# A change to a kernel

A Trainium2 kernel in Tile for eight cores. Each change is traced through the code before it is run; then its result is given, and at the end why.

## The inputs

From the reference program:

~~~python
D_MODEL = 1024
BATCH = 1
SEQ = 256
DEPTH = 2
GRID_W = 64
CTX_LEN = 256
HEAD_DIM = 64
ROPE_THETA = 10000.0
EPS = 1e-6
NEG_INF = -1e30
Q_BLOCK = 128
POOL_GROUPS = 4
POOL_GROUP_DIM = 64
POOL_DIM = POOL_GROUPS * POOL_GROUP_DIM
POOL_WINDOWS = (2, 4, 8, 16)
B_Q_HEADS = 12
B_KV_HEADS = 4
D_IN_EVEN = POOL_DIM + (B_Q_HEADS + 2 * B_KV_HEADS) * HEAD_DIM
D_MIX_EVEN = POOL_DIM + B_Q_HEADS * HEAD_DIM
C_Q_HEADS = 16
C_KV_HEADS = 4
WINDOW = 128
D_IN_ODD = (C_Q_HEADS + 2 * C_KV_HEADS) * HEAD_DIM
D_MIX_ODD = C_Q_HEADS * HEAD_DIM
PEER_HEADS = 8
PEER_NKEYS = 128
PEER_N_EXPERTS = PEER_NKEYS * PEER_NKEYS
PEER_DKEY = 256
PEER_TOPK = 16
PEER_CHUNK = 128
N_EVEN = (DEPTH + 1) // 2
N_ODD = DEPTH // 2
kernel_name = "hybrid_pool_gqa_swa_peer_dit"
_drawn_inputs = setup_float32
def setup_float32(seed: int = 0) -> dict:
    key = jax.random.key(0)
    ks = jax.random.split(key, 24)
    D = D_MODEL
    nrm = jax.random.normal
    f32 = jnp.float32
    return {
        "x": nrm(ks[0], (BATCH, SEQ, D), f32),
        "c": nrm(ks[1], (BATCH, D), f32),
        "ctx": nrm(ks[2], (BATCH, CTX_LEN, D), f32),
        "c_ctx": nrm(ks[3], (D,), f32),
        "ada_w": nrm(ks[4], (DEPTH, D, 6 * D), f32) * (0.5 * D ** -0.5),
        "ada_b": nrm(ks[5], (DEPTH, 6 * D), f32) * 0.02,
        "norm1_g": 1.0 + 0.05 * nrm(ks[6], (DEPTH, D), f32),
        "norm2_g": 1.0 + 0.05 * nrm(ks[7], (DEPTH, D), f32),
        "final_g": 1.0 + 0.05 * nrm(ks[8], (D,), f32),
        "e_w_in": nrm(ks[9], (N_EVEN, D, D_IN_EVEN), f32) * D ** -0.5,
        "e_q_norm_g": 1.0 + 0.05 * nrm(ks[10], (N_EVEN, HEAD_DIM), f32),
        "e_k_norm_g": 1.0 + 0.05 * nrm(ks[11], (N_EVEN, HEAD_DIM), f32),
        "e_pool_w": nrm(ks[12], (N_EVEN, POOL_GROUPS, POOL_GROUP_DIM, POOL_GROUP_DIM), f32) * POOL_GROUP_DIM ** -0.5,
        "e_pool_scale": 1.0 + 0.1 * nrm(ks[13], (N_EVEN, POOL_DIM), f32),
        "e_w_out": nrm(ks[14], (N_EVEN, D_MIX_EVEN, D), f32) * D_MIX_EVEN ** -0.5,
        "o_w_in": nrm(ks[15], (N_ODD, D, D_IN_ODD), f32) * D ** -0.5,
        "o_sink": nrm(ks[16], (N_ODD, C_Q_HEADS), f32) * 0.5,
        "o_w_out": nrm(ks[17], (N_ODD, D_MIX_ODD, D), f32) * D_MIX_ODD ** -0.5,
        "p_w_q": nrm(ks[18], (DEPTH, D, PEER_HEADS * PEER_DKEY), f32) * D ** -0.5,
        "p_keys1": nrm(ks[19], (DEPTH, PEER_NKEYS, PEER_DKEY // 2), f32) * (PEER_DKEY // 2) ** -0.5,
        "p_keys2": nrm(ks[20], (DEPTH, PEER_NKEYS, PEER_DKEY // 2), f32) * (PEER_DKEY // 2) ** -0.5,
        "p_u": nrm(ks[21], (DEPTH, PEER_N_EXPERTS, D), f32) * D ** -0.5,
        "p_v": nrm(ks[22], (DEPTH, PEER_N_EXPERTS, D), f32),
    }
def setup_float32(seed=0):
    import zlib
    import numpy as np
    out = dict(_drawn_inputs(seed))
    spreads = {}
    factors = {'e_q_norm_g': 3.848, 'e_k_norm_g': 4.708, 'o_sink': 32.169}
    for name, (base, spread) in spreads.items():
        noise = np.random.default_rng([zlib.crc32(name.encode()), seed]).standard_normal(out[name].shape)
        drawn = base * np.exp(spread * noise) if base else spread * noise
        out[name] = jnp.asarray(drawn.astype(out[name].dtype))
    for name, factor in factors.items():
        out[name] = (out[name] * factor).astype(out[name].dtype)
    return out
def setup_inputs():
    return {k: jnp.asarray(v).astype(jnp.bfloat16) for k, v in setup_float32(0).items()}
~~~

## The kernel

This version passes the check below. Parts that the changes do not touch are left out, as marked.

~~~python
import numpy as np
import ml_dtypes
from concourse import bass, mybir
F32 = mybir.dt.float32
F16 = mybir.dt.float16
BF = mybir.dt.bfloat16
U32 = mybir.dt.uint32
ALU = mybir.AluOpType
ACTF = mybir.ActivationFunctionType
AX = mybir.AxisListType
GROUPS = [list(range(8))]
ALL8 = ("core_a", "core_b", "hbm")
EPS = 1e-6
def input_shard_spec():
    return {
        "x": (None, ALL8, None),
        "ctx": (None, ALL8, None),
        "ada_w": (None, None, ALL8),
        "ada_b": (None, ALL8),
        "p_w_q": (None, None, ALL8),
        "p_u": (None, ALL8, None),
        "p_v": (None, ALL8, None),
    }
def _tables():
# ... lines 25 to 63 left out
    sel = np.tile(np.eye(16), (8, 1))
# ... lines 65 to 69 left out
    packi = np.tile(packi[None], (128, 1))
    return rope, perm, bones, pool, mask, onehot, sel, packi
def kernel(tc, ins, outs):
    nc = tc.nc
    V, S, T, G, SP = nc.vector, nc.scalar, nc.tensor, nc.gpsimd, nc.sync
    rope_n, perm_n, bones_n, pool_n, mask_n, onehot_n, sel_n, packi_n = _tables()
    bfn = ml_dtypes.bfloat16
    rope_d = nc.inline_tensor(rope_n.reshape(8, 128, 64), name="rope_c")
# ... lines 78 to 85 left out
    with ExitStack() as es:
        pool = es.enter_context(tc.tile_pool(name="sb", bufs=1))
        E_ = mybir.EngineType
        es.enter_context(tc.manual_schedule(engines={E_.PE, E_.Activation, E_.DVE, E_.SP}))
        psp = es.enter_context(tc.tile_pool(name="ps", bufs=8, space=bass.MemoryType.PSUM))
        def ps(shape, dt=F32):
            return psp.tile(shape, dt, name="bank", tag="bank")
        def sb(shape, dt, name, bufs=None, tag=None):
            return pool.tile(shape, dt, name=name, tag=tag or name, bufs=bufs or 1)
        def t4(shape, dt, name):
            return sb(shape, dt, name, tag="t4", bufs=8)
        def t2(shape, dt, name):
            return sb(shape, dt, name, tag="t2", bufs=8)
        def warm(n):
            j = ps([128, 256])
            for _ in range(n):
                T.matmul(j[:], identb, bfc[:], start=True, stop=True)
        def bc(ap, axis, n):
            a = ap.unsqueeze(axis)
            shp = list(a.shape)
            shp[axis] = n
            return a.to_broadcast(shp)
        def gate(dma, on):
            tc.add_manual_dep(dma.ins, on.ins.name,
                              mybir.DependencyInfo(mybir.DependencyClass.Sync, mybir.DependencyReason.DATA),
                              reason="pace the prefetch")
        def gather(*sets):
            outs_ = [o for _, os_ in sets for o in os_]
            with tc.collective(replica_groups=GROUPS, shared_outs=[o[:] for o in outs_], sems=len(sets)) as cc:
                tots = []
                for sem, (pairs, _) in zip(cc.sems, sets):
                    tot = 0
                    for kind, o, i, pat in pairs:
                        tot += cc.remote_dma_broadcast_einops(o, i, remote_sem=sem, **{kind: pat})
                    tots.append(tot)
                for sem, tot, (_, os_) in zip(cc.sems, tots, sets):
                    cc.wait_inc(sem, tot, acquire=[o[:] for o in os_])
        NATLOG = "natural_log_exp_and_others"
        cvec = sb([128, 2, 8], BF, "cvec")
        bfc = sb([128, 256], BF, "bfc")
        xin = t2([64, 1024], BF, "xin")
        def load_ada(l, on=None, small=None):
            t = sb([128, 8, 768], BF, f"ada{l}", tag="ab"[l] + "16")
            src = ins["ada_w"][l].rearrange("(p k) n -> p k n", k=8)
# ... lines 130 to 153 left out
        w_in = ins["e_w_in"][0].rearrange("(c p) n -> p c n", p=128)
        wk = sb([128, 8, 256], BF, "wk0", tag="w4", bufs=3)
        SP.dma_start(out=wk[:], in_=w_in[:, :, 1024:1280])
# ... lines 157 to 169 left out
        def ada_mm(p, w, j, k0_, k1_):
            for k in range(k0_, k1_):
                mm = T.matmul(p[:, j, :], w[:, k, 128 * j:128 * j + 128], silh[:, k, :], start=k == k0_, stop=k == k1_ - 1)
            return mm
        def ada_bias(l, src):
            own = sb([128, 6, 2], F32, f"mown{l}")
            return own, V.tensor_tensor(own[:], src[:], bc(vT[:, 32 + 6 * l:38 + 6 * l], 2, 2), ALU.add)
        def ada_send(l, own):
            al = sb([128, 8, 12], F32, f"mall{l}")
            gather(([("repeat", al[:], own[:].rearrange("p j s -> p (j s)"), "R p f -> S p R f")], [al]))
            return al
        def ada_mods(l, al):
            m = al[:].rearrange("p r (j s) -> p (r j) s", s=2).rearrange("p (m c) s -> p m c s", m=6)
            a1 = sb([128, 8, 2], F32, f"a1_{l}")
            a2 = sb([128, 8, 2], F32, f"a2_{l}")
            for a, mi, gi in ((a1, 1, 8 * l), (a2, 4, 16 + 8 * l)):
                V.scalar_tensor_tensor(a[:], m[:, mi], 1.0, bc(vT[:, gi:gi + 8], 2, 2), ALU.add, ALU.mult)
            return dict(sh1=m[:, 0], a1=a1[:], g1=m[:, 2], sh2=m[:, 3], a2=a2[:], g2=m[:, 5])
        def row_scale(sq, nt):
            p = ps([128, 64])
            for c in range(8):
                T.matmul(p[:, 0:nt], onesb, sq[:, c, 0:nt], start=c == 0, stop=c == 7)
            ln = sb([128, 64], F32, "nln")
            S.activation(ln[:, 0:nt], p[:, 0:nt], ACTF.Ln, bias=eps[:], scale=1.0 / 1024)
            rs = sb([128, 64], F32, "nrs")
            S.activation(rs[:, 0:nt], ln[:, 0:nt], ACTF.Exp, scale=-0.5)
            return rs
        def stats(t0, t1):
            sq = t2([128, 8, 64], BF, "nsq")
            S.activation(sq[:, :, 0:t1 - t0], xT[:, :, t0:t1], ACTF.Square)
            return row_scale(sq, t1 - t0)
# ... lines 201 to 223 left out
        V.tensor_tensor(mown[:], adap[3][:], mown[:], ALU.add)
        for h in range(2):
            SP.dma_start(out=vecsB[h:h + 1, :].rearrange("a (b d) -> a b d", b=2),
                         in_=(ins["e_q_norm_g"], ins["e_k_norm_g"])[h][:, :].unsqueeze(1).to_broadcast([1, 2, 64]))
        SP.dma_start(out=vecsB[2:4, :], in_=ins["e_pool_scale"][:, :].rearrange("l (c p) -> (l c) p", p=128))
        SP.dma_start(out=vecsB[4:12, :], in_=ins["final_g"][:].rearrange("(c p) -> c p", p=128))
        f32c = sb([128, 256], F32, "f32c")
        SP.dma_start(out=f32c[:], in_=f32c_d[:, :])
        permf, bonesf = f32c[:, 0:128], f32c[:, 128:256]
        pid = SP.partition_id()
        ropec = sb([128, 2, 32], F32, "ropec")
        SP.dma_start(out=ropec[:], in_=rope_d[bass.ds(pid, 1), :, :].rearrange("o p (a t) -> (o p) a t", a=2))
        wq = sb([128, 8, 768], BF, "wq0", tag="b16")
        for gp in range(2):
            for h in range(2):
                gate(SP.dma_start(out=wq[:, 4 * h:4 * h + 4, 384 * gp:384 * gp + 384],
                                  in_=w_in[:, 4 * h:4 * h + 4, 256 + 384 * gp:640 + 384 * gp]), own0)
        wu = sb([128, 8, 256], BF, "wu0", tag="w4", bufs=3)
        SP.dma_start(out=wu[:], in_=w_in[:, :, 0:256])
        wv = sb([128, 8, 256], BF, "wv0", tag="w4", bufs=3)
        al0 = ada_send(0, mown)
        def sv_(ap, nt):
            return ap.rearrange("p c (s t) -> p c s t", s=nt // 32)
        def norm_begin(a, b, nt, name):
            return dict(a=a, b=b, nt=nt, xa=t2([128, 8, 64], F32, "xa"), sq=t2([128, 8, 64], BF, "nsq"),
                        h=sb([128, 8, nt], F16, name, tag="hT"))
        def norm_part(n, t0, t1, fold=True):
            S.activation(n["sq"][:, :, t0:t1], xT[:, :, t0:t1], ACTF.Square)
            for s_ in range(t0 // 32, (t1 + 31) // 32):
                c0, c1 = max(t0, 32 * s_), min(t1, 32 * s_ + 32)
                V.tensor_tensor(n["xa"][:, :, c0:c1], xT[:, :, c0:c1], bc(n["a"][:, :, s_], 2, c1 - c0), ALU.mult)
        def norm_all(n, cs):
            nt = n["nt"]
            S.activation(n["sq"][:, cs, 0:nt], xT[:, cs, 0:nt], ACTF.Square)
            V.tensor_tensor(sv_(n["xa"][:, cs, 0:nt], nt), sv_(xT[:, cs, 0:nt], nt), bc(n["a"][:, cs, 0:nt // 32], 3, 32), ALU.mult)
        def norm_end(n, filler=lambda: None):
            nt, ns, xa, h, b = n["nt"], n["nt"] // 32, n["xa"], n["h"], n["b"]
            rs = row_scale(n["sq"], nt)
            extra = filler()
            for c0 in (0, 4):
                cs = slice(c0, c0 + 4)
                V.tensor_tensor(xa[:, cs, 0:nt], xa[:, cs, 0:nt], bc(rs[:, 0:nt], 1, 4), ALU.mult)
                n["last"] = V.tensor_tensor(sv_(h[:, cs], nt), sv_(xa[:, cs, 0:nt], nt), bc(b[:, cs, 0:ns], 3, 32), ALU.add)
            return h, extra
        def rope_begin(src, nch):
            p = ps([128, nch, 32])
            T.matmul(p[:], permf, src, start=True, stop=True)
            ra = t2([128, 10, 32], F32, "rope1")
            V.tensor_tensor(ra[:, 0:nch], src, bc(ropec[:, 0], 1, nch), ALU.mult)
            return p, ra
        def rope_mid(p, nch):
            rb = t2([128, 10, 32], F32, "rope2")
            V.tensor_tensor(rb[:, 0:nch], p[:], bc(ropec[:, 1], 1, nch), ALU.mult)
            return rb
        def rope_end(p, ra, nch, dst):
            rb = rope_mid(p, nch)
            return V.tensor_tensor(dst, ra[:, 0:nch], rb[:, 0:nch], ALU.add)
        def rope_apply(src, nch, dst):
            return rope_end(*rope_begin(src, nch), nch, dst)
        def load_u(l):
            raw = sb([128, 16, 1024], BF, f"rawU{l}", tag="big", bufs=2)
            UT = sb([128, 16, 8, 128], BF, f"UT{l}", tag="big", bufs=2)
            return raw, UT
        def load_u_piece(l, raw, k, on=None):
            d = SP.dma_start(out=raw[:, 2 * k:2 * k + 2, :],
                             in_=ins["p_u"][l, 256 * k:256 * k + 256, :].rearrange("(e p) d -> p e d", p=128))
            if on is not None:
                gate(d, on)
        def tr_pe(raw, e):
            up = ps([128, 8, 128], BF)
            for c in range(8):
                T.transpose(up[:, c, :], raw[:, e, 128 * c:128 * c + 128], identb)
            return up
        def tr_ev(UT, e, up, act):
            (S.copy if act else V.tensor_copy)(UT[:, e], up[:])
        def transpose_u(raw, UT, e, act):
            tr_ev(UT, e, tr_pe(raw, e), act)
        def load_v(l, on, k0_=0, k1_=8, Vt=None):
            if Vt is None:
                Vt = sb([128, 16, 1024], BF, f"Vt{l}", tag="big", bufs=2)
            for k in range(k0_, k1_):
                d = SP.dma_start(out=Vt[:, 2 * k:2 * k + 2, :],
                                 in_=ins["p_v"][l, 256 * k:256 * k + 256, :].rearrange("(e p) d -> p e d", p=128))
                gate(d, on)
            return Vt
        def load_pq(l, on=None):
            pwq = sb([128, 8, 256], BF, f"pwq{l}", tag="w4", bufs=3)
            kin = sb([128, 2, 128], BF, f"kin{l}", tag="kin")
            for d in (SP.dma_start(out=pwq[:], in_=ins["p_w_q"][l].rearrange("(c p) n -> p c n", p=128)),
                      SP.dma_start(out=kin[:, 0, :], in_=ins["p_keys1"][l]),
                      SP.dma_start(out=kin[:, 1, :], in_=ins["p_keys2"][l])):
                if on is not None:
                    gate(d, on)
            return pwq, kin
        def prep_keys(l, kin):
            kp = ps([128, 2, 128], BF)
            for h in range(2):
                T.transpose(kp[:, h, :], kin[:, h, :], identb)
            kT = sb([128, 2, 128], BF, f"kT{l}")
            V.tensor_copy(kT[:], kp[:])
            return kT
        def exchange_kv(kt, nv, cols):
            kv = t4([128, 8, 2, 64], F16, "kall")
            uvall = t4([128, 4, 512], F16, "uvall")
            gather(([("repeat", kv[:].rearrange("p r g t -> p r (g t)"), kt, "R p f -> S p R f")], [kv]))
            def send_v():
                gather(([("repeat", uvall[:, q, cols], nv[16 * q:16 * q + 16, :], "R p f -> S (R p) f") for q in range(4)], [uvall]))
            return kv, uvall, send_v
        def keyview(kall, par, gp, q0, q1):
            return kall[64 * par:64 * par + 64, :, gp, 16 * q0:16 * q1].rearrange("p r (q t) -> p q r t", t=16)
        mixT = sb([128, 8, 64], F16, "mixT")
        def out_proj(w, nt, g1, n, filler, ev):
            ns = nt // 32
            yps = []
            for c0 in (0, 4):
                yp = ps([128, 4, nt])
                for c in range(4):
                    for k in range(8):
                        T.matmul(yp[:, c, :], w[:, k, 128 * (c0 + c):128 * (c0 + c) + 128], mixT[:, k, 0:nt], start=k == 0, stop=k == 7)
                yps.append(yp)
            ups = filler()
            for c0 in (0, 4):
                yp = yps[c0 // 4]
                cs = slice(c0, c0 + 4)
                ty = t2([128, 4, 64], F32, "ty")
                V.tensor_tensor(sv_(ty[:, :, 0:nt], nt), sv_(yp[:], nt), bc(g1[:, cs, 0:ns], 3, 32), ALU.mult)
                V.tensor_tensor(xT[:, cs, 0:nt], xT[:, cs, 0:nt], ty[:, :, 0:nt], ALU.add)
                norm_all(n, cs)
                ev(c0, ups)
        def peer(l, NT, pwq, kT, UT, h2T, g2, hooks):
            C = NT // 16
            run = lambda k: hooks[k]() if k in hooks else None
            run2 = lambda k, x: hooks[k](x) if k in hooks else None
            h2 = [sb([128, 8, 4, NT], F16, "h2" + x, tag="h2" + x) for x in "ab"]
            gather(*[([("repeat", h2[i][:].rearrange("p r c t -> p r (c t)"), h2T[:, 4 * i:4 * i + 4, :].rearrange("p c t -> p (c t)"),
                        "R p f -> S p R f")], [h2[i]]) for i in range(2)])
            qT = t2([128, 2, C, 8, 16], F16, "qT")
            qps = [ps([128, 8, NT]) for _ in range(2)]
            for i in range(2):
                for h in range(2):
                    for c in range(4):
                        mm = T.matmul(qps[h][:], pwq[:, 4 * i + c, 128 * h:128 * h + 128], h2[i][:, :, c, :],
                                       start=i + c == 0, stop=i * c == 3)
                        qmm = mm if i + h + c == 0 else qmm
            late = hooks["late"]
            trA = [(e, hooks["tr"](e)) for e in late[:C // 2]]
            for h in range(2):
                qv = qps[h][:].rearrange("p r (c t) -> p c r t", t=16)
                if h:
                    S.copy(qT[:, h], qv)
                else:
                    V.tensor_copy(qT[:, h], qv)
            hooks["qmm"](qmm)
            for e, up in trA:
                tr_ev(UT, e, up, True)
            spk = t4([128, C, 2, 128], U32, "spk")
            for h in range(2):
                scp = ps([128, C, 128])
                for c in range(C):
                    T.matmul(scp[:, c, :], qT[:, h, c], kT[:, h, :], start=True, stop=True)
                V.scalar_tensor_tensor(spk[:, :, h, :], scp[:].bitcast(U32), 0xFFFFFF80, bc(iota1, 1, C), ALU.bitwise_and, ALU.bitwise_or)
            for e in late[C // 2:]:
                tr_ev(UT, e, hooks["tr"](e), True)
            A = sb([128, C, 16, 8, 16], F16, f"A{l}", tag="a16")
            def dense_pe(e):
                ap_ = ps([128, 8, NT])
                for c in range(8):
                    T.matmul(ap_[:], UT[:, e, c, :], h2[c // 4][:, :, c % 4, :], start=c == 0, stop=c == 7)
                return ap_
            def dense_act(e, ap_):
                S.activation(A[:, :, e], ap_[:].rearrange("p r (c t) -> p c r t", t=16), ACTF.Gelu)
            def dense(e):
                dense_act(e, dense_pe(e))
            n0, n1, ahead = (5, 7, (10, 12, 14, 15)) if C == 4 else (5, 7, (11, 16))
            aps = []
            for e in range(n0):
                aps.append(dense_pe(e))
                if C == 4:
                    dense_act(e, aps[e])
                run(("dense", e))
            v = sb([128, C, 2, 16], F32, "v16")
            spf = spk[:].bitcast(F32)
            for c, h in [(c, h) for h in range(2) for c in range(0, C, 2)]:
                tmps = [sb([128, 128], F32, "mrt", bufs=2) for _ in range(2)]
                for i in range(2):
                    V.max(v[:, c + i, h, 0:8], spf[:, c + i, h, :])
                for i in range(2):
                    V.match_replace(tmps[i][:], v[:, c + i, h, 0:8], spf[:, c + i, h, :], -3.0e38)
                for i in range(2):
                    V.max(v[:, c + i, h, 8:16], tmps[i][:])
# ... lines 414 to 429 left out
            L = sb([128, C, 48], F16, "L")
# ... lines 431 to 440 left out
            V.tensor_scalar(eu[:], v[:].bitcast(U32), 0x7F, None, ALU.bitwise_and)
            ex = (t4 if C == 4 else t2)([128, C, 2, 16, 16], F16, "ex")
            for h in range(2):
                G.tensor_copy(ex[:, :, h], bc(eu[:, :, h, :], 3, 16))
# ... lines 445 to 467 left out
            LT = t2([48, 8, C, 16], F16, "LT")
# ... lines 469 to 475 left out
            def outer(O1, O2, Gs, b, act):
                gp_ = ps([128, 4, 128])
                for k in range(4):
                    T.matmul(gp_[:, k, :], O2[:, :, 4 * b + k], O1[:, :, 4 * b + k], start=True, stop=True)
                (S.copy if act else V.tensor_copy)(Gs[:, :, 4 * b:4 * b + 4], gp_[:].rearrange("p k e -> p e k"))
            def send_g(Gs):
                Gr = t4([128, 8, 16, 16], F16, "Gr")
                gather(([("rearrange", Gr[:].rearrange("p r e t -> p r (e t)"), Gs[:].rearrange("p (s e) t -> p s (e t)", s=8),
                          "R p S f -> S p R f")], [Gr]))
                Grs.append(Gr)
            def expand(c, O1, O2):
                Gs = t4([128, 128, 16], F16, "Gs")
                for b in range(4):
                    outer(O1, O2, Gs, b, C == 4 or b % 2 == 0)
                send_g(Gs)
            def weigh(c):
                for e0 in range(0, 16, 16 if c else 4):
                    e_ = slice(e0, e0 + (16 if c else 4))
                    V.tensor_tensor(A[:, c, e_], A[:, c, e_], Grs[c][:].rearrange("p r e t -> p e r t")[:, e_], ALU.mult)
# ... lines 495 to 546 left out
            def finish_part(c, prs, k0_, k1_, between=lambda: None):
                ts = slice(16 * c, 16 * c + 16)
                tp = ps([128, 8, 16])
                per = 8 // len(prs)
                for k in range(k0_, k1_):
                    T.matmul(tp[:, k, :], prs[k // per][:, 128 * (k % per):128 * (k % per) + 128], selh, start=True, stop=True)
                ty = t2([128, 8, 16], F32, "pty")
                V.tensor_tensor(ty[:, k0_:k1_], tp[:, k0_:k1_], bc(g2[:, k0_:k1_, c // 2], 2, 16), ALU.mult)
                between()
                V.tensor_tensor(xT[:, k0_:k1_, ts], xT[:, k0_:k1_, ts], ty[:, k0_:k1_], ALU.add)
            prs_ = {}
            fin = lambda q: finish_part(q, prs_[q], 0, 8)
            for c in range(C):
# ... lines 560 to 565 left out
                for j, (c0, c1) in enumerate(blocks):
# ... lines 567 to 584 left out
                    elif not split and j == 1:
                        gather(([a2a(pr[0][:], po[0][:])], [pr[0]]))
            run("post_v")
            for j in range(C == 4, 2):
                finish_part(C - 1, prs_[C - 1], 4 * j, 4 * j + 4, lambda: run(("between", j)))
                run(("last", j))
        warm(14)
        m0 = ada_mods(0, al0)
        hT = sb([128, 8, 64], F16, "hT0", tag="hT")
        for c0 in (4, 0):
            cs = slice(c0, c0 + 4)
            V.tensor_tensor(sv_(xn[:, cs], 64), sv_(xn[:, cs], 64), bc(m0["a1"][:, cs], 3, 32), ALU.mult)
            V.tensor_tensor(sv_(hT[:, cs], 64), sv_(xn[:, cs], 64), bc(m0["sh1"][:, cs], 3, 32), ALU.add)
        kp_ = ps([128, 2, 64])
        for gp in range(2):
# ... lines 600 to 602 left out
        qp0, qp1 = ps([128, 3, 64]), ps([128, 3, 64])
        def q_proj(gp, i0, i1):
            p = (qp0, qp1)[gp]
            for i in range(i0, i1):
                for par in range(2):
                    for c in range(8):
                        T.matmul(p[64 * par:64 * par + 64, i, :], wqv[:, c, gp, par, i, :], hT[:, c, :], start=c == 0, stop=c == 7)
# ... lines 610 to 613 left out
        def norm_ss(p, i0, i1):
            S.activation(qsq[:, i0:i1], p[:], ACTF.Square)
            ss = ps([128, (i1 - i0) * 64])
            T.matmul(ss[:], bonesf, fl(qsq, i0, i1), start=True, stop=True)
            return ss
        def norm_fin(p, ss, i0, i1, gcol):
            S.activation(fl(qkrs, i0, i1), ss[:], ACTF.Ln, bias=eps[:], scale=1.0 / 64)
            S.activation(fl(qkrs, i0, i1), fl(qkrs, i0, i1), ACTF.Exp, scale=-0.5)
            V.scalar_tensor_tensor(qn[:, i0:i1], p[:], vT[:, gcol:gcol + 1], qkrs[:, i0:i1], ALU.mult, ALU.mult)
        vB_ps = ps([128, 12], BF)
        T.transpose(vB_ps[:], vecsB[:], identb[0:12, 0:12])
        V.tensor_copy(vT[:, 44:56], vB_ps[:])
        q_proj(0, 0, 1)
        kss = norm_ss(kp_, 6, 8)
        q_proj(0, 1, 3)
        norm_fin(kp_, kss, 6, 8, 45)
        k0 = sb([128, 2, 2, 32], F16, "k0")
        k0i = rope_apply(qn[:, 6:8, 0:32], 2, k0[:, :, 0])
        V.tensor_copy(k0[:, :, 1], qn[:, 6:8, 32:64])
        uv = sb([64, 512], F16, "uv")
        kall, uvall, send_v = exchange_kv(k0[:].rearrange("p g s t -> p (g s t)"), uv, slice(0, 512))
        qk = sb([128, 2, 6, 32], F16, "qk")
        uvp = ps([64, 512])
        def uv_proj(j):
            for c in range(8):
                T.matmul(uvp[:, 256 * j:256 * j + 256], hT[:, c, :], (wu, wv)[j][:, c, :], start=c == 0, stop=c == 7)
        q_proj(1, 0, 3)
        qss0 = norm_ss(qp0, 0, 3)
        qss1 = norm_ss(qp1, 3, 6)
        uv_proj(0)
        norm_fin(qp0, qss0, 0, 3, 44)
        ro0 = rope_begin(qn[:, 0:3, 0:32], 3)
        norm_fin(qp1, qss1, 3, 6, 44)
        rope_end(*ro0, 3, qk[:, 0, 0:3])
        V.tensor_copy(qk[:, 1, 0:3], qn[:, 0:3, 32:64])
        rope_apply(qn[:, 3:6, 0:32], 3, qk[:, 0, 3:6])
        V.tensor_copy(qk[:, 1, 3:6], qn[:, 3:6, 32:64])
        gate(SP.dma_start(out=wv[:], in_=w_in[:, :, 1280:1536]), k0i)
        f16c = sb([128, 144], F16, "f16c")
        SP.dma_start(out=f16c[:], in_=f16c_d[:, :])
        identh, selh = f16c[:, 0:128], f16c[:, 128:144]
        wout = sb([128, 8, 1024], BF, "wout0", tag="c16")
        SP.dma_start(out=wout[:, 0:2, :], in_=ins["e_w_out"][0][0:256, :].rearrange("(c p) n -> p c n", p=128))
        rawU, UT = load_u(0)
        load_u_piece(0, rawU, 0, k0i)
        poolc = sb([128, 2, 4, 32], F16, "poolc")
        SP.dma_start(out=poolc[:], in_=pool_d[bass.ds(pid, 1), :, :].rearrange("o p (q g t) -> (o p) q g t", q=2, g=4))
        for par in range(2):
            SP.dma_start(out=poolw[64 * par:64 * par + 64, :, 64 * par:64 * par + 64],
                         in_=ins["e_pool_w"][0].rearrange("(gp par) c d -> par c gp d", par=2)[par])
        pwq0 = sb([128, 8, 256], BF, "pwq0", tag="w4", bufs=3)
        kin0 = sb([128, 2, 128], BF, "kin0", tag="kin")
        packi = sb([128, 240], U32, "packi")
        iota1, candpos = packi[:, 0:128], packi[:, 128:240]
        w_out = ins["e_w_out"][0]
        def load_wout(g):
            gp, par = g // 2, g % 2
            return SP.dma_start(out=wout[64 * par:64 * par + 64, 2 + 3 * gp:5 + 3 * gp, :],
                                in_=w_out[256 + 192 * g:448 + 192 * g, :].rearrange("(i d) n -> d i n", d=64))
        for g in range(4):
            load_wout(g)
        def load_rest(on):
            for k in (1, 2, 3):
                load_u_piece(0, rawU, k, on)
            SP.dma_start(out=kin0[:, 0, :], in_=ins["p_keys1"][0])
            SP.dma_start(out=kin0[:, 1, :], in_=ins["p_keys2"][0])
            SP.dma_start(out=pwq0[:], in_=ins["p_w_q"][0].rearrange("(c p) n -> p c n", p=128))
            for k in (4, 5):
                load_u_piece(0, rawU, k)
        Pms, sps, scs = [], [], []
        for g in range(4):
            gp, par = g // 2, g % 2
            rows = slice(64 * par, 64 * par + 64)
            if gp == 0:
                scs.append(ps([96, 2, 256]))
            sl_ = ps([96, 512])
            T.matmul(sl_[:], qk[rows, 0, 3 * gp:3 * gp + 3, :], keyview(kall, par, gp, 0, 4), start=True, stop=True)
            T.matmul(scs[par][:, gp, :], qk[rows, 1, 3 * gp:3 * gp + 3, :], keyview(kall, par, gp, 2, 4), start=True, stop=True)
            sps.append((sl_[:], scs[par][:, gp, :]))
            Pms.append(t2([96, 768], F16, "Pm"))
        uv_proj(1)
        up0 = tr_pe(rawU, 0)
        sm = sb([96, 4, 8], F32, "sm")
        smg = sm[:].rearrange("p a (h par s) -> p a h par s", h=2, par=2)
        def neg(ap0, ap1):
            V.tensor_scalar(ap1, ap0, -0.125, None, ALU.mult)
        def lat_max(g):
            V.reduce_max(sm[:, 0, 2 * g:2 * g + 1], sps[g][0], axis=AX.X)
        def ctx_max(par):
            V.reduce_max(smg[:, 0, :, par, 1], scs[par][:], axis=AX.X)
        lat_max(0)
        lat_max(1)
        neg(smg[:, 0, 0, :, 0], smg[:, 1, 0, :, 0])
        for par in range(2):
            ctx_max(par)
            neg(smg[:, 0, :, par, 1], smg[:, 1, :, par, 1])
        lat_max(2)
        lat_max(3)
        neg(smg[:, 0, 1, :, 0], smg[:, 1, 1, :, 0])
        warm(4)
        up1 = tr_pe(rawU, 1)
        warm(8)
        for g, s in ((0, 0), (1, 0), (0, 1), (None, None), (1, 1), (2, 0), (2, 1), (3, 0), (3, 1)):
            if g is None:
                load_rest(S.copy(uv[:], uvp[:]))
                send_v()
                continue
            i = 2 * g + s
            S.activation(Pms[g][:, 512 * s:768 if s else 512], sps[g][s], ACTF.Exp,
                         bias=sm[:, 1, i:i + 1], scale=0.125, accum_out=sm[:, 2, i:i + 1])
        def attn_norm(g):
            V.reciprocal(sm[:, 3, 2 * g:2 * g + 2], sm[:, 2, 2 * g:2 * g + 2])
            for s in range(2):
                pm = Pms[g][:, 512 * s:768 if s else 512]
                V.tensor_scalar(pm, pm, sm[:, 3, 2 * g + s:2 * g + s + 1], None, ALU.mult)
        def attn_T(g):
            tp = ps([128, 6, 96], F16)
            for k in range(6):
                T.transpose(tp[:, k, :], Pms[g][:, 128 * k:128 * k + 128], identh[0:96, 0:96])
            return tp
        def attn_PT(tp, act):
            PT = t2([128, 6, 128], F16, "PT")
            (S.copy if act else V.tensor_copy)(PT[:, :, 0:96], tp[:])
            return PT
        def attn_PV(g, PT):
            gp, par = g // 2, g % 2
            rows = slice(64 * par, 64 * par + 64)
            vc = slice(256 + 64 * g, 320 + 64 * g)
            for k in range(4):
                T.matmul(po0[gp][rows, 0:96], uvall[:, k, vc], PT[:, k, 0:96], start=k == 0, stop=k == 3)
            for k in range(2):
                T.matmul(po0[gp][rows, 96:192], uvall[:, 2 + k, vc], PT[:, 4 + k, 0:96], start=k == 0, stop=k == 1)
        def mix_evac(gp, act):
            src = po0[gp][:].rearrange("p (s i t) -> p s i t", s=2, i=3)
            for s in range(2):
                (S.copy if act else V.tensor_copy)(mixT[:, 2 + 3 * gp:5 + 3 * gp, 32 * s:32 * s + 32], src[:, s])
        attn_norm(0)
        attn_norm(1)
        tp0 = attn_T(0)
        PT0 = attn_PT(tp0, False)
        warm(2)
        tp1 = attn_T(1)
        attn_norm(2)
        PT1 = attn_PT(tp1, False)
        pp = ps([128, 2, 64])
        for g in range(4):
# ... lines 760 to 764 left out
        pT = sb([128, 2, 64], F16, "pT")
        S.copy(pT[:], pp[:])
        attn_norm(3)
        po0 = [ps([128, 192]) for _ in range(2)]
        tp2 = attn_T(2)
        PT2 = attn_PT(tp2, True)
        attn_PV(0, PT0)
        attn_PV(1, PT1)
        tp3 = attn_T(3)
        PT3 = attn_PT(tp3, False)
        pm_ = ps([128, 2, 64])
        for gp in range(2):
            T.matmul(pm_[:, gp, :], poolw[:, gp, :], pT[:, gp, :], start=True, stop=True)
        V.tensor_tensor(mixT[:, 0:2, :], pm_[:], bc(vT[:, 46:48], 2, 64), ALU.mult)
        attn_PV(2, PT2)
        tr_ev(UT, 0, up0, True)
        attn_PV(3, PT3)
        mix_evac(0, True)
        mix_evac(1, False)
        tr_ev(UT, 1, up1, True)
        n2 = norm_begin(m0["a2"], m0["sh2"], 64, "h2T")
        def ev0(c0, ups):
            if c0:
                for i in (0, 1):
                    tr_ev(UT, 2 + i, ups[i], False)
        out_proj(wout, 64, m0["g1"], n2, lambda: [tr_pe(rawU, e) for e in (2, 3)], ev0)
        h2T, side = norm_end(n2, lambda: [tr_pe(rawU, e) for e in (4, 5, 6)])
        load_u_piece(0, rawU, 6, n2["last"])
        load_u_piece(0, rawU, 7, n2["last"])
        SP.dma_start(out=packi[:], in_=packi_d[:, :])
        for e, up in zip((4, 5, 6), side):
            tr_ev(UT, e, up, True)
        kT0 = prep_keys(0, kin0)
        for e in range(7, 12):
            transpose_u(rawU, UT, e, e % 2 == 0)
        st = {}
        def after_q0(qmm):
            st["ada"] = load_ada(1, qmm)
            st["V0"] = load_v(0, qmm)
            maskc = sb([32, 256], BF, "maskc")
            SP.dma_start(out=maskc[:], in_=mask_d[bass.ds(pid, 1), :, :].rearrange("o p k -> (o p) k"))
            onehc = sb([32, 128], BF, "onehc")
            SP.dma_start(out=onehc[:], in_=oneh_d[:, :])
            sinkb = sb([128, 4], BF, "sinkb")
            for i in range(4):
                SP.dma_start(out=sinkb[32 * i:32 * i + 32, :],
                             in_=ins["o_sink"][:, :].rearrange("o (g i) -> o i g", i=4)[:, i, :].to_broadcast([32, 4]))
            st["attn1"] = maskc, onehc, sinkb
        def ada1_pe(j):
            def go():
                if j == 0:
                    st["adap"] = ps([128, 6, 2])
                ada_mm(st["adap"], st["ada"], j, 0, 8)
                if j == 5:
                    st["adac"] = sb([128, 6, 2], F32, "adac")
                    S.copy(st["adac"][:], st["adap"][:])
            return go
        def ada1():
            own, mm = ada_bias(1, st["adac"])
            st["al1"] = ada_send(1, own)
            load_w1(mm)
        def load_w1(mm):
            w_in1 = ins["o_w_in"][0].rearrange("(c p) n -> p c n", p=128)
            wk1 = sb([128, 8, 256], BF, "wk1", tag="w4", bufs=3)
            gate(SP.dma_start(out=wk1[:], in_=w_in1[:, :, 1024:1280]), mm)
            wq1 = sb([128, 8, 1024], BF, "wq1", tag="c16")
            for h in range(4):
                gate(SP.dma_start(out=wq1[:, 2 * h:2 * h + 2, :], in_=w_in1[:, 2 * h:2 * h + 2, 0:1024]), mm)
            wv1 = sb([128, 8, 256], BF, "wv1", tag="w4", bufs=3)
            gate(SP.dma_start(out=wv1[:], in_=w_in1[:, :, 1280:1536]), mm)
            st["w1"] = wq1, wk1, wv1
            st["raw1"] = sb([128, 16, 1024], BF, "rawU1", tag="big", bufs=2)
        def load_1():
            go = [lambda mm, k=k: load_u_piece(1, st["raw1"], k, mm) for k in range(8)]
            def wout_piece(i):
                def f(mm):
                    if i == 0:
                        st["wout1"] = sb([128, 8, 1024], BF, "wout1", tag="b16")
                    gp, par = i // 2, i % 2
                    g = 2 * gp + par
                    gate(SP.dma_start(out=st["wout1"][64 * par:64 * par + 64, 4 * gp:4 * gp + 4, :],
                                      in_=ins["o_w_out"][0, 256 * g:256 * g + 256, :].rearrange("(i d) n -> d i n", d=64)), mm)
                return f
            def pq(mm):
                st["pq1"] = load_pq(1, mm)
            return go + [wout_piece(i) for i in range(4)] + [pq]
        def prep1():
            st["m1"] = ada_mods(1, st["al1"])
            sinkf = sb([128, 4], F32, "sinkf")
            V.tensor_copy(sinkf[:], st["attn1"][2][:])
            st["sinkf"] = sinkf
        def tr1(e, act):
            transpose_u(st["raw1"], st["UT1"], e, act)
        def norm1_part(s_, t0, t1, cs=slice(0, 8)):
            m, n = st["m1"], st["n1"]
            S.activation(n["sq"][:, cs, t0:t1], xT[:, cs, t0:t1], ACTF.Square)
            V.tensor_tensor(n["xa"][:, cs, t0:t1], xT[:, cs, t0:t1], bc(m["a1"][:, cs, s_], 2, t1 - t0), ALU.mult)
        def norm1_end(s_, filler=lambda: None):
            n, ts = st["n1"], slice(32 * s_, 32 * s_ + 32)
            rs = row_scale(n["sq"][:, :, ts], 32)
            filler()
            V.tensor_tensor(n["xa"][:, :, ts], n["xa"][:, :, ts], bc(rs[:, 0:32], 1, 8), ALU.mult)
            V.tensor_tensor(n["h"][:, :, ts], n["xa"][:, :, ts], bc(st["m1"]["sh1"][:, :, s_], 2, 32), ALU.add)
        def k1_proj(s_):
            p = ps([128, 2, 32])
            for gp in range(2):
                for c in range(8):
                    T.matmul(p[:, gp, :], st["w1"][1][:, c, 128 * gp:128 * gp + 128], st["n1"]["h"][:, c, 32 * s_:32 * s_ + 32],
                             start=c == 0, stop=c == 7)
            return p
        def v1_proj():
            p = ps([64, 256])
            for c in range(8):
                T.matmul(p[:], st["n1"]["h"][:, c, :], st["w1"][2][:, c, :], start=c == 0, stop=c == 7)
            return p
# ... lines 880 to 891 left out
        def exchange1(s_):
            kx = t4([128, 8, 2, 32], F16, "kall")
            gather(([("repeat", kx[:].rearrange("p r g t -> p r (g t)"), st["k1"][:, s_].rearrange("p g t -> p (g t)"),
                      "R p f -> S p R f")], [kx]))
            return kx
        def exchange_v1(v1):
            vx = t4([128, 4, 256], F16, "uvall")
            gather(([("repeat", vx[:, q, :], v1[16 * q:16 * q + 16, :], "R p f -> S (R p) f") for q in range(4)], [vx]))
            return vx
        def lat_begin(fin, mm):
            fin(1)
            st["n1"] = dict(xa=t2([128, 8, 64], F32, "xa"), sq=t2([128, 8, 64], BF, "nsq"), h=sb([128, 8, 64], F16, "hT1", tag="hT"))
            norm1_part(0, 0, 32)
        def lat_k():
            st["k1"] = sb([128, 2, 2, 32], F16, "k1", tag="k0")
            V.tensor_copy(st["qk1f"][:, 8:10], k1_proj(0)[:])
        def lat_rope_q(gp):
            if gp == 0:
                st["qk1"] = sb([128, 8, 32], F16, "qk1", tag="qk")
            rope_apply(st["qk1f"][:, 4 * gp:4 * gp + 4], 4, st["qk1"][:, 4 * gp:4 * gp + 4])
        def lat_rope_q1(between):
            p, ra = rope_begin(st["qk1f"][:, 4:8], 4)
            yield
            rb = rope_mid(p, 4)
            between()
            V.tensor_tensor(st["qk1"][:, 4:8], ra[:, 0:4], rb[:, 0:4], ALU.add)
            yield
        def ctx_begin(fin, mm):
            fin(2)
            norm1_part(1, 32, 48)
        def key1(kx, g):
            gp, par = g // 2, g % 2
            return kx[64 * par:64 * par + 64, :, gp, :].rearrange("p r (q t) -> p q r t", t=16)
        def after_v():
            st["UT1"] = sb([128, 16, 8, 128], BF, "UT1", tag="big", bufs=2)
            st["qk1f"] = t2([128, 10, 32], F32, "qk1f")
            lat_k()
            q1_proj(0, 0, 3)
            src = st["qk1f"][:, 8:10]
            p, ra = rope_begin(src, 2)
            rb = rope_mid(p, 2)
            st["rk"] = lambda: V.tensor_tensor(st["k1"][:, 0], ra[:, 0:2], rb[:, 0:2], ALU.add)
        def lat_mask(g):
            maskc, onehc, _ = st["attn1"]
            sp = ps([128, 512])
            T.matmul(sp[:, 0:256], onehc[:], maskc[:], start=True, stop=False)
            st["sp"].append(sp)
        def lat_scores(g):
            gp, par = g // 2, g % 2
            T.matmul(st["sp"][g][:, 0:256], st["qk1"][64 * par:64 * par + 64, 4 * gp:4 * gp + 4, :], key1(st["kl"], g), start=False, stop=True)
        vh = {}
        at = lambda g, f: vh.setdefault(("vmm", g // 32, g % 32), []).append(f)
        for i, f in enumerate(load_1()):
            at(7 * i, lambda fin, mm, f=f: f(mm))
        at(32 + 24, lambda fin, mm: fin(0))
        at(64 + 24, lat_begin)
        at(64 + 30, lambda fin, mm: norm1_end(0))
        at(96 + 24, ctx_begin)
        peer(0, 64, pwq0, kT0, UT, h2T, m0["g2"],
             {"qmm": after_q0, "mid": ada1, "V": lambda: st["V0"],
              "prep": prep1, "late": (12, 13, 14, 15), "post_v": after_v, "tr": lambda e: tr_pe(rawU, e), **vh,
              ("between", 1): lambda: st["rk"](),
              ("last", 0): lambda: norm1_part(1, 48, 64, slice(0, 4)),
              ("last", 1): lambda: norm1_part(1, 48, 64, slice(4, 8)),
              **{("dense", j + 1): ada1_pe(j) for j in range(6)}})
        rawU1, UT1, m1, sinkf = st["raw1"], st["UT1"], st["m1"], st["sinkf"]
        st["kl"] = exchange1(0)
        q1_proj(0, 3, 4)
        sps = st["sp"] = []
        for g in (0, 1):
            lat_mask(g)
        q1_proj(1, 0, 1)
        def beside_stats():
            lat_rope_q(0)
            q1_proj(1, 1, 4)
            for g in (0, 1):
                lat_scores(g)
            for g in (2, 3):
                lat_mask(g)
# ... lines 971 to 975 left out
        k1p = k1_proj(1)
        S.copy(st["k1"][:, 1], k1p[:])
        kc = exchange1(1)
        next(rq)
# ... lines 980 to 993 left out
        ups = [tr_pe(rawU1, e) for e in (2, 3)]
# ... lines 995 to 1017 left out
        def attn1_norm(g):
            V.tensor_tensor(sm[:, 6, g:g + 1], sm[:, 4, g:g + 1], sm[:, 5, g:g + 1], ALU.add)
            V.reciprocal(sm[:, 6, g:g + 1], sm[:, 6, g:g + 1])
            V.tensor_scalar(Pms[g][:], Pms[g][:], sm[:, 6, g:g + 1], None, ALU.mult)
        def attn1_T(g):
            tp = ps([128, 4, 128], F16)
            for k in range(4):
                T.transpose(tp[:, k, :], Pms[g][:, 128 * k:128 * k + 128], identh)
            return tp
        def attn1_PT(tp, act):
            PT = t2([128, 6, 128], F16, "PT")
            (S.copy if act else V.tensor_copy)(PT[:, 0:4, :], tp[:])
            return PT
        def attn1_PV(g, PT):
            gp, par = g // 2, g % 2
            rows = slice(64 * par, 64 * par + 64)
            vc = slice(64 * g, 64 * g + 64)
            for k in range(4):
                T.matmul(po1[gp][rows, :], vx[:, k, vc], PT[:, k, :], start=k == 0, stop=k == 3)
        def mix1(gp, act):
            (S.copy if act else V.tensor_copy)(mixT[:, 4 * gp:4 * gp + 4, 0:32], po1[gp][:].rearrange("p (i t) -> p i t", t=32))
# ... lines 1039 to 1063 left out
        n2 = norm_begin(m1["a2"], m1["sh2"], 32, "h2T1")
        def ev1(c0, ups):
            if c0:
                for i in (0, 1):
                    tr_ev(UT1, 6 + i, ups[i], False)
        out_proj(st["wout1"], 32, m1["g1"], n2, lambda: [tr_pe(rawU1, e) for e in (6, 7)], ev1)
        h2T1, side = norm_end(n2, lambda: [tr_pe(rawU1, e) for e in (8, 9)])
        for e, up in zip((8, 9), side):
# ... lines 1072 to 1076 left out
        def after_q1(qmm):
            st["V1"] = load_v(1, qmm, 0, 4)
        oall = t4([128, 2, 1024], BF, "oall")
        out_st = {}
        def emit_sq(q, k0_, k1_):
            if k0_ == 0:
                out_st[q] = dict(sq=t2([128, 8, 64], BF, "nsq"), xn=t2([128, 8, 16], F16, "xn"), op=[])
            ts = slice(16 * q, 16 * q + 16)
            sq, xn = out_st[q]["sq"], out_st[q]["xn"]
            S.activation(sq[:, k0_:k1_, 0:16], xT[:, k0_:k1_, ts], ACTF.Square)
            V.tensor_tensor(xn[:, k0_:k1_], xT[:, k0_:k1_, ts], bc(vT[:, 48 + k0_:48 + k1_], 2, 16), ALU.mult)
        def emit_tr(q, h):
            op = ps([16, 4, 128], F16)
            for c in range(4):
                T.transpose(op[:, c, :], out_st[q]["xn"][:, 4 * h + c, :], identh)
            out_st[q]["op"].append(op)
        def emit_rs(q):
            sq = out_st[q]["sq"]
            p = ps([16, 1])
            for c in range(8):
                T.matmul(p[:], sq[:, c, 0:16], onesb[:, 0:1], start=c == 0, stop=c == 7)
            rs = sb([16, 2], F32, "ors", bufs=2)
            S.activation(rs[:, 0:1], p[:], ACTF.Ln, bias=eps[0:16], scale=1.0 / 1024)
            S.activation(rs[:, 1:2], rs[:, 0:1], ACTF.Exp, scale=-0.5)
            out_st[q]["rs"] = rs
        def emit_row(q):
            rs, ops = out_st[q]["rs"], out_st[q]["op"]
            orow = t2([16, 1024], BF, "orow")
            for h in range(2):
                V.tensor_scalar(orow[:, 512 * h:512 * h + 512], ops[h][:].rearrange("t c p -> t (c p)"), rs[:, 1:2], None, ALU.mult)
            out_st[q]["row"] = orow
        def emit_out(q):
            gather(([("repeat", oall[:, q, :], out_st[q]["row"][:], "R p f -> S (R p) f")], [oall[:, q, :]]))
            SP.dma_start(out=outs[0][0].rearrange("(r q t) d -> q r t d", q=2, t=16)[q], in_=oall[:, q, :])
        def out0(fin, mm):
            fin(0)
            emit_sq(0, 0, 8)
        def last0():
            emit_sq(1, 0, 4)
            emit_tr(1, 0)
        def out1():
            emit_sq(1, 4, 8)
            emit_rs(1)
            emit_tr(1, 1)
            emit_row(1)
            emit_out(1)
        def mid0(fin, mm):
            emit_rs(0)
            emit_tr(0, 0)
        def end0(fin, mm):
            emit_tr(0, 1)
            emit_row(0)
# ... lines 1129 to 1136 left out
~~~

## The check

Each version is built for the chip and then run in the instruction-level simulator with its race detector on. The run must end, and the outputs must be finite and agree with the reference within bounds. A version can fail by a data race, a semaphore race, a deadlock, NaN or inf, wrong values, a read of memory that it has not written, or a refusal by the build. The simulator fills memory that was never written with NaN and refuses most reads of bytes that still belong to an earlier tile. Tile gives a tile its slot at its first write; tiles of one tag take their slots in the order in which the code first writes them, while other ready work may be reordered; a deadlock over slots is found when the kernel is built. The race detector takes semaphore waits and drains, with what follows from them, as order. Queue order serves between TensorE's matmuls and transposes, except in the row-tile case below; on another engine it does not order a compute instruction's write after an earlier compute instruction's read, whatever the distance. It also counts as data races, when nothing orders them, two engines on one PSUM bank and 32-partition quadrant, reads included; two matmuls from different row tiles of one tiling mode into one bank and quadrant; and two Pool instructions in which different Q7 cores both read or both write the same 16 partitions, the cores being counted from each operand's start partition. A wait on an engine's compute instruction covers its earlier compute instructions. Most reads of SBUF or PSUM bytes last written under another tensor's name are refused, padding included.

## Change 1, to the kernel above

~~~diff
--- before.py
+++ after.py
@@ -230,16 +230,16 @@
         f32c = sb([128, 256], F32, "f32c")
         SP.dma_start(out=f32c[:], in_=f32c_d[:, :])
         permf, bonesf = f32c[:, 0:128], f32c[:, 128:256]
-        pid = SP.partition_id()
-        ropec = sb([128, 2, 32], F32, "ropec")
-        SP.dma_start(out=ropec[:], in_=rope_d[bass.ds(pid, 1), :, :].rearrange("o p (a t) -> (o p) a t", a=2))
         wq = sb([128, 8, 768], BF, "wq0", tag="b16")
         for gp in range(2):
             for h in range(2):
                 gate(SP.dma_start(out=wq[:, 4 * h:4 * h + 4, 384 * gp:384 * gp + 384],
                                   in_=w_in[:, 4 * h:4 * h + 4, 256 + 384 * gp:640 + 384 * gp]), own0)
         wu = sb([128, 8, 256], BF, "wu0", tag="w4", bufs=3)
-        SP.dma_start(out=wu[:], in_=w_in[:, :, 0:256])
+        pid = SP.partition_id()
+        ropec = sb([128, 2, 32], F32, "ropec")
+        SP.dma_start(out=ropec[:], in_=rope_d[bass.ds(pid, 1), :, :].rearrange("o p (a t) -> (o p) a t", a=2))
+        SP.dma_start(out=wu[:, 0:4, :], in_=w_in[:, 0:4, 0:256])
         wv = sb([128, 8, 256], BF, "wv0", tag="w4", bufs=3)
         al0 = ada_send(0, mown)
         def sv_(ap, nt):
@@ -382,7 +382,9 @@
                 for c in range(C):
                     T.matmul(scp[:, c, :], qT[:, h, c], kT[:, h, :], start=True, stop=True)
                 V.scalar_tensor_tensor(spk[:, :, h, :], scp[:].bitcast(U32), 0xFFFFFF80, bc(iota1, 1, C), ALU.bitwise_and, ALU.bitwise_or)
-            for e in late[C // 2:]:
+            rest = list(late[C // 2:])
+            while len(rest) > (5 if C == 4 else 0):
+                e = rest.pop(0)
                 tr_ev(UT, e, hooks["tr"](e), True)
             A = sb([128, C, 16, 8, 16], F16, f"A{l}", tag="a16")
             def dense_pe(e):
@@ -401,6 +403,9 @@
                 if C == 4:
                     dense_act(e, aps[e])
                 run(("dense", e))
+                if rest:
+                    x = rest.pop(0)
+                    tr_ev(UT, x, hooks["tr"](x), True)
             v = sb([128, C, 2, 16], F32, "v16")
             spf = spk[:].bitcast(F32)
             for c, h in [(c, h) for h in range(2) for c in range(0, C, 2)]:
@@ -623,9 +628,8 @@
         vB_ps = ps([128, 12], BF)
         T.transpose(vB_ps[:], vecsB[:], identb[0:12, 0:12])
         V.tensor_copy(vT[:, 44:56], vB_ps[:])
-        q_proj(0, 0, 1)
         kss = norm_ss(kp_, 6, 8)
-        q_proj(0, 1, 3)
+        warm(4)
         norm_fin(kp_, kss, 6, 8, 45)
         k0 = sb([128, 2, 2, 32], F16, "k0")
         k0i = rope_apply(qn[:, 6:8, 0:32], 2, k0[:, :, 0])
@@ -637,6 +641,7 @@
         def uv_proj(j):
             for c in range(8):
                 T.matmul(uvp[:, 256 * j:256 * j + 256], hT[:, c, :], (wu, wv)[j][:, c, :], start=c == 0, stop=c == 7)
+        q_proj(0, 0, 3)
         q_proj(1, 0, 3)
         qss0 = norm_ss(qp0, 0, 3)
         qss1 = norm_ss(qp1, 3, 6)
@@ -648,14 +653,14 @@
         V.tensor_copy(qk[:, 1, 0:3], qn[:, 0:3, 32:64])
         rope_apply(qn[:, 3:6, 0:32], 3, qk[:, 0, 3:6])
         V.tensor_copy(qk[:, 1, 3:6], qn[:, 3:6, 32:64])
-        gate(SP.dma_start(out=wv[:], in_=w_in[:, :, 1280:1536]), k0i)
+        gate(SP.dma_start(out=wu[:, 4:8, :], in_=w_in[:, 4:8, 0:256]), k0i)
+        SP.dma_start(out=wv[:], in_=w_in[:, :, 1280:1536])
         f16c = sb([128, 144], F16, "f16c")
         SP.dma_start(out=f16c[:], in_=f16c_d[:, :])
         identh, selh = f16c[:, 0:128], f16c[:, 128:144]
         wout = sb([128, 8, 1024], BF, "wout0", tag="c16")
         SP.dma_start(out=wout[:, 0:2, :], in_=ins["e_w_out"][0][0:256, :].rearrange("(c p) n -> p c n", p=128))
         rawU, UT = load_u(0)
-        load_u_piece(0, rawU, 0, k0i)
         poolc = sb([128, 2, 4, 32], F16, "poolc")
         SP.dma_start(out=poolc[:], in_=pool_d[bass.ds(pid, 1), :, :].rearrange("o p (q g t) -> (o p) q g t", q=2, g=4))
         for par in range(2):
@@ -670,16 +675,17 @@
             gp, par = g // 2, g % 2
             return SP.dma_start(out=wout[64 * par:64 * par + 64, 2 + 3 * gp:5 + 3 * gp, :],
                                 in_=w_out[256 + 192 * g:448 + 192 * g, :].rearrange("(i d) n -> d i n", d=64))
-        for g in range(4):
-            load_wout(g)
+        load_wout(0)
         def load_rest(on):
-            for k in (1, 2, 3):
-                load_u_piece(0, rawU, k, on)
+            gate(load_wout(1), on)
+            load_wout(2)
+            load_wout(3)
+            for k in (0, 1, 2):
+                load_u_piece(0, rawU, k)
             SP.dma_start(out=kin0[:, 0, :], in_=ins["p_keys1"][0])
             SP.dma_start(out=kin0[:, 1, :], in_=ins["p_keys2"][0])
             SP.dma_start(out=pwq0[:], in_=ins["p_w_q"][0].rearrange("(c p) n -> p c n", p=128))
-            for k in (4, 5):
-                load_u_piece(0, rawU, k)
+            load_u_piece(0, rawU, 3)
         Pms, sps, scs = [], [], []
         for g in range(4):
             gp, par = g // 2, g % 2
@@ -692,7 +698,8 @@
             sps.append((sl_[:], scs[par][:, gp, :]))
             Pms.append(t2([96, 768], F16, "Pm"))
         uv_proj(1)
-        up0 = tr_pe(rawU, 0)
+        load_rest(S.copy(uv[:], uvp[:]))
+        send_v()
         sm = sb([96, 4, 8], F32, "sm")
         smg = sm[:].rearrange("p a (h par s) -> p a h par s", h=2, par=2)
         def neg(ap0, ap1):
@@ -710,14 +717,8 @@
         lat_max(2)
         lat_max(3)
         neg(smg[:, 0, 1, :, 0], smg[:, 1, 1, :, 0])
-        warm(4)
-        up1 = tr_pe(rawU, 1)
-        warm(8)
-        for g, s in ((0, 0), (1, 0), (0, 1), (None, None), (1, 1), (2, 0), (2, 1), (3, 0), (3, 1)):
-            if g is None:
-                load_rest(S.copy(uv[:], uvp[:]))
-                send_v()
-                continue
+        warm(16)
+        for g, s in ((0, 0), (1, 0), (0, 1), (1, 1), (2, 0), (2, 1), (3, 0), (3, 1)):
             i = 2 * g + s
             S.activation(Pms[g][:, 512 * s:768 if s else 512], sps[g][s], ACTF.Exp,
                          bias=sm[:, 1, i:i + 1], scale=0.125, accum_out=sm[:, 2, i:i + 1])
@@ -777,25 +778,25 @@
             T.matmul(pm_[:, gp, :], poolw[:, gp, :], pT[:, gp, :], start=True, stop=True)
         V.tensor_tensor(mixT[:, 0:2, :], pm_[:], bc(vT[:, 46:48], 2, 64), ALU.mult)
         attn_PV(2, PT2)
-        tr_ev(UT, 0, up0, True)
         attn_PV(3, PT3)
         mix_evac(0, True)
         mix_evac(1, False)
-        tr_ev(UT, 1, up1, True)
         n2 = norm_begin(m0["a2"], m0["sh2"], 64, "h2T")
         def ev0(c0, ups):
             if c0:
                 for i in (0, 1):
-                    tr_ev(UT, 2 + i, ups[i], False)
-        out_proj(wout, 64, m0["g1"], n2, lambda: [tr_pe(rawU, e) for e in (2, 3)], ev0)
-        h2T, side = norm_end(n2, lambda: [tr_pe(rawU, e) for e in (4, 5, 6)])
+                    tr_ev(UT, i, ups[i], False)
+        out_proj(wout, 64, m0["g1"], n2, lambda: [tr_pe(rawU, e) for e in (0, 1)], ev0)
+        h2T, side = norm_end(n2, lambda: [tr_pe(rawU, e) for e in (2, 3, 4)])
+        load_u_piece(0, rawU, 4, n2["last"])
+        load_u_piece(0, rawU, 5, n2["last"])
         load_u_piece(0, rawU, 6, n2["last"])
         load_u_piece(0, rawU, 7, n2["last"])
         SP.dma_start(out=packi[:], in_=packi_d[:, :])
-        for e, up in zip((4, 5, 6), side):
+        for e, up in zip((2, 3, 4), side):
             tr_ev(UT, e, up, True)
         kT0 = prep_keys(0, kin0)
-        for e in range(7, 12):
+        for e in range(5, 8):
             transpose_u(rawU, UT, e, e % 2 == 0)
         st = {}
         def after_q0(qmm):
@@ -949,7 +950,7 @@
         at(96 + 24, ctx_begin)
         peer(0, 64, pwq0, kT0, UT, h2T, m0["g2"],
              {"qmm": after_q0, "mid": ada1, "V": lambda: st["V0"],
-              "prep": prep1, "late": (12, 13, 14, 15), "post_v": after_v, "tr": lambda e: tr_pe(rawU, e), **vh,
+              "prep": prep1, "late": (8, 9, 10, 11, 12, 13, 14, 15), "post_v": after_v, "tr": lambda e: tr_pe(rawU, e), **vh,
               ("between", 1): lambda: st["rk"](),
               ("last", 0): lambda: norm1_part(1, 48, 64, slice(0, 4)),
               ("last", 1): lambda: norm1_part(1, 48, 64, slice(4, 8)),
~~~

### Trace

1. Diff, hunk by hunk.
- Constants: `pid` and `ropec` move below the `wq` DMAs; `wu` (tag `w4`, bufs 3) is loaded for chunks 0:4 only.
- `peer`, scores: the `late[C // 2:]` loop becomes a list `rest`; some transposes move on.
- `peer`, dense loop: one `rest` transpose per trip, one `bank` each.
- K path: `q_proj(0, ...)` leaves the gap around `norm_ss`; `warm(4)` enters.
- Projection: `q_proj(0, 0, 3)` is placed after `def uv_proj`.
- Loads after `qk`: `wu[:, 4:8, :]` is loaded here, gated on `k0i`; `wv` loses its gate; `rawU` piece 0 leaves.
- `load_wout` / `load_rest`: wout pieces 1 to 3 and `rawU` pieces 0 to 3 are issued in `load_rest`.
- After `uv_proj(1)`: `load_rest(S.copy(...))` and `send_v()` move here; `up0` and `up1` go; `warm(16)`.
- Out projection: transposes renumbered 0,1 / 2,3,4 / 5..7; pieces 4 to 7 gated on `n2["last"]`.
- Hooks: `late` becomes 8..15.

2. `ropec`. Its first printed reader is `rope_begin` in the K path, far later in the code than its DMA. `pid` is used by that DMA and later ones only. The move alters timing alone.

3. `wu` halves. Is every byte of `wu` written before its first read? Writers: `SP.dma_start(out=wu[:, 0:4, :], ...)` early, and `gate(SP.dma_start(out=wu[:, 4:8, :], ...), k0i)` after the last `V.tensor_copy(qk[:, 1, 3:6], ...)`. The reader is `uv_proj(0)`, which the diff does not move: it stands after `qss1 = norm_ss(qp1, 3, 6)` and before `norm_fin(qp0, ...)`.
 Trips by hand, with j = 0: c = 0 reads `wu[:, 0, :]`, written. c = 3 reads `wu[:, 3, :]`, written. c = 4 reads `wu[:, 4, :]`, 256 bf16 (512 bytes) per partition, whose only DMA comes later in the code. c = 7 is the same.

4. Could Tile reorder that DMA ahead of the read? Dependencies follow the access history in code order. At c = 4 the history holds only the write to 0:4, which does not overlap, so there is no write to wait for. The later DMA then meets an earlier read and becomes a write after read: it waits for the matmuls. So the matmul at c = 4 reads before the bytes arrive on every schedule, and the ordering itself is no race.

5. What lies in those bytes? The `w4` tag has 3 slots; first writes in the code run `wk`, `wu`, `wv`, then `pwq0`. `wu` takes a slot that no earlier tile of the tag held, so chunks 4:8 (2048 bytes per partition) were never written. They hold the simulator's NaN fill. The matmuls would put NaN into all of `uvp[:, 0:256]`, the half that feeds the pool branch. The first thing met is the read of unwritten memory itself.

6. `wv` as comparison: its DMA precedes `uv_proj(1)` in the code, after the scores. Written before read. Its dropped gate costs little: SP issues it behind the gated `wu` DMA, and it goes to its own slot.

7. Does a build-time deadlock come before any run? PSUM has 8 slots of `bank`. In the scores part 4 `sl_`, 2 `scs` and `uvp` make 7, and `up0` is gone, so `warm(16)` can take the eighth; `uvp` is released by the copy that now precedes the exps. The pressure falls. The copy on ACT needs `uv_proj(1)`, which needs `wv`; SP reaches that after `k0i` and after the reads of `uv_proj(0)`, neither of which waits on anything later.
 `pwq0` is the fourth `w4` tile; `wk` is done by then. No cycle appears.

8. `rawU` pieces: piece k covers e = 2k, 2k+1. `load_rest` writes 0..3, covering e = 0..7, before `tr_pe` of 0,1, then 2,3,4, then 5..7. Pieces 4..7 cover 8..15, issued before `peer`. The counts agree.

9. `rest` for C = 4: `late` has 8 entries, `late[:2]` = 8, 9 are taken as `trA`, `rest` = 10..15, six entries. The while pops 10, leaving five; the dense loop with n0 = 5 pops 11 (e = 0), 13 (e = 2), 15 (e = 4). Dense e = 0..4 reads `UT` 0..4 only, evacuated earlier. For C = 2 the while empties the list, as the old loop did.

10. `V0` in the `big` tag (2 slots) takes `rawU`'s slot, and `load_v` is called in `after_q0`, before transposes 10..15 in code. The slot is released only after all accessors, so SP waits for transpose 15 on PE. PE before it needs `ada1_pe(0)` to `(3)`, whose `load_ada` is issued on SP ahead of `load_v`. `load_ada` is partly left out; the printed call order suffices. No cycle.

11. K path: `kss` needs `kp_` only, and `qp0` is fully written by `q_proj(0, 0, 3)` before `norm_ss(qp0, 0, 3)`. `f16c`, which gives `identh`, still loads ahead of the attention transposes. `wout` pieces 1 to 3 precede `out_proj`.

12. Weighing. One fault, certain on every schedule: `uv_proj(0)` at c = 4..7 reads the half of `wu` whose DMA the code issues only afterwards. The remaining moves close. The run is expected to stop at a read of never-written memory; the nearest rival label is NaN, should the fill be noticed only in the product.

Verdict before the run: it reads memory that it has not written, or goes out of bounds (chance of passing: 3 in 100).

### Result

The version read memory that it had not written, or went out of bounds.

~~~text
concourse.bass_interp.WorkerFailure: Worker process crashed during simulation: 1 (exit code 1), 2 (exit code 1), 3 (exit code 1), 4 (exit code 1), 5 (exit code 1), 6 (exit code 1), 7 (exit code 1), 8 (exit code 1)
Worker 1 raised RuntimeError: Attempt to read data for sbuf tensor wu0_237 (id: 28) accessed memory that's uninitialized
(The other workers' errors are in this exception's `raised`, and on stderr.)
~~~

## Trying a fix

Steps 3 to 5 found this fault: Worker 1's uninitialized `wu0_237` is the tile `wu`, whose chunks 4:8 `uv_proj(0)` reads before their DMA stands in the code. Issuing that DMA before `q_proj(0, 0, 3)` keeps its `k0i` gate and the projection order.

~~~diff
--- before.py
+++ after.py
@@ -642,4 +642,5 @@
             for c in range(8):
                 T.matmul(uvp[:, 256 * j:256 * j + 256], hT[:, c, :], (wu, wv)[j][:, c, :], start=c == 0, stop=c == 7)
+        gate(SP.dma_start(out=wu[:, 4:8, :], in_=w_in[:, 4:8, 0:256]), k0i)
         q_proj(0, 0, 3)
         q_proj(1, 0, 3)
@@ -654,5 +655,4 @@
         rope_apply(qn[:, 3:6, 0:32], 3, qk[:, 0, 3:6])
         V.tensor_copy(qk[:, 1, 3:6], qn[:, 3:6, 32:64])
-        gate(SP.dma_start(out=wu[:, 4:8, :], in_=w_in[:, 4:8, 0:256]), k0i)
         SP.dma_start(out=wv[:], in_=w_in[:, :, 1280:1536])
         f16c = sb([128, 144], F16, "f16c")
~~~

The second half of `wu` is now written before its first read in code order, so the matmuls at c = 4..7 wait for it. SP still issues it after the same loads and before `wv`, and `k0i` needs only the K path, so no cycle arises. No tile is added. What remains is a fault hidden behind the first, in the moved transposes or in left-out lines. Chance of passing: 88 in 100.

The patched version passed the check.

The patched version passed, and it differs only in where that DMA stands, which confirms the load placed after its reader as the fault; the check met no other behind it. It was not run on a chip. The patch cures the fault and keeps the split and the gate on `k0i`. In PE's order the query's `rope_begin` matmul now stands behind the wait of `uv_proj(0)` for the second half. Calling `uv_proj(0)` beside `uv_proj(1)`, after the loads, would also put the reader behind both DMAs in code order (not run).

## Why change 1 failed

The rule is that a read must find written bytes. Tile takes dependencies from code order, so a load that stands after its reader waits for the reader instead. In the kernel before the change, one DMA filled the whole tile ahead of `al0`.

A chip would be harmed too (not run): by the code's order the matmuls would multiply whatever SBUF held in half of the contraction, spoiling columns 0 to 255 of `uvp`.

The trace in hindsight. The forecast before the first run was right. Steps 3 and 4 decided it: Tile cannot turn a later write into an earlier one. Step 5's slot count holds as well.

Step 10's "PE before it needs `ada1_pe(0)` to `(3)`" holds: the keys are `("dense", j + 1)`, and transpose 15 follows `run(("dense", 4))`. Transposes 8 and 9 read `rawU` before `hooks["qmm"](qmm)`; their evacuations come after it but read PSUM.

The first result settles `wu`; the patched version shows no deadlock of the kind that steps 7 and 10 ruled out.

To carry over. When a load is split and one part is moved later, find the first read of each part in code order: under Tile a read placed before its DMA gets no wait for it, and the DMA waits for the read instead.
